# A change to a kernel

A Trainium2 kernel in Tile. Each change is traced through the code before it is run; then its result is given, and at the end why.

## The inputs

From the reference program:

~~~python
D_MODEL = 1024
BATCH = 1
SEQ = 2048
DEPTH = 1
CHUNK = 64
N_META = 16
N_MIXERS = 4
NORM_EPS = 1e-6
S5_GROUP = 16
S5_GROUPS = D_MODEL // S5_GROUP
S5_STATE = 64
S5_DT_MIN = 1e-3
S5_DT_MAX = 1e-1
RG_WIDTH = (4 * D_MODEL // 3) // 64 * 64
RG_BLOCKS = 16
RG_BLOCK = RG_WIDTH // RG_BLOCKS
RG_CONV = 4
RG_C = 8.0
SB_HEADS = 16
SB_HEAD_DIM = D_MODEL // SB_HEADS
SB_QBLOCK = 128
HG_HEADS = 8
HG_HEAD_DIM = D_MODEL // HG_HEADS
HG_BLOCK = math.gcd(CHUNK, N_META)
D_FF = (8 * D_MODEL // 3 + 127) // 128 * 128
FFN_CONV = 3
kernel_name = 'hybrid_streaming_encoder'
_first_inputs = setup_inputs
_narrow_inputs = setup_inputs
~~~

The reference program's inputs, by name, type and shape:

~~~text
x: float32 [1, 2048, 1024]
meta_tokens: float32 [16, 1024]
norm_mix: float32 [1, 1024]
norm_ffn: float32 [1, 1024]
s5_w_in: float32 [1, 1024, 1024]
s5_lam_re: float32 [1, 64, 64]
s5_lam_im: float32 [1, 64, 64]
s5_log_dt: float32 [1, 64]
s5_b_re: float32 [1, 64, 64, 16]
s5_b_im: float32 [1, 64, 64, 16]
s5_c_re: float32 [1, 64, 16, 64]
s5_c_im: float32 [1, 64, 16, 64]
s5_d: float32 [1, 1024]
s5_w_glu: float32 [1, 1024, 2048]
rg_w_in: float32 [0, 1024, 2688]
rg_conv_w: float32 [0, 4, 1344]
rg_conv_b: float32 [0, 1344]
rg_w_a: float32 [0, 16, 84, 84]
rg_b_a: float32 [0, 1344]
rg_w_i: float32 [0, 16, 84, 84]
rg_b_i: float32 [0, 1344]
rg_lambda: float32 [0, 1344]
rg_w_out: float32 [0, 1344, 1024]
sb_w_qkv: float32 [0, 1024, 3072]
sb_q_norm: float32 [0, 64]
sb_k_norm: float32 [0, 64]
sb_w_out: float32 [0, 1024, 1024]
hg_w_in: float32 [0, 1024, 4096]
hg_gamma: float32 [1, 1024]
hg_o_norm: float32 [0, 1024]
hg_w_out: float32 [0, 1024, 1024]
ffn_w_up: float32 [1, 1024, 5632]
ffn_conv_w: float32 [1, 3, 5632]
ffn_conv_b: float32 [1, 5632]
ffn_w_down: float32 [1, 2816, 1024]
~~~

## The kernel

This version passes the check below. Parts that the changes do not touch are left out, as marked.

~~~python
import itertools
import math
from contextlib import ExitStack
import concourse.bass as bass
import concourse.tile as tile
from concourse import mybir
from concourse.masks import make_identity
from concourse._compat import with_exitstack
F16 = mybir.dt.float16
F32 = mybir.dt.float32
AF = mybir.ActivationFunctionType
ALU = mybir.AluOpType
P = 128
D = 1024
DK = 8
T = 16
NCB = 8
G = 8
FF = 2816
NF = 22
EPS = 1e-6
WS = 16.0
YS = 0.25
GS = 64.0
AS = 1.0 / 16.0
def _split(v, bits):
    m, e = math.frexp(v)
    return math.ldexp(math.floor(m * 2.0 ** bits), e - bits)
TWO_PI = 2.0 * math.pi
CW1 = _split(TWO_PI, 10)
CW2 = _split(TWO_PI - CW1, 10)
CW3 = TWO_PI - CW1 - CW2
RND = 1.5 * 2.0 ** 23
PI_IN = 3.1415925
@with_exitstack
def tile_kernel(ctx: ExitStack, tc: tile.TileContext, x, meta, norm_mix, norm_ffn, w_in, lam_re, lam_im, log_dt,
                b_re, b_im, c_re, c_im, d_skip, w_glu, w_up, conv_w, conv_b, w_down, out):
    nc = tc.nc
    V, A, PE, PO, SY = nc.vector, nc.scalar, nc.tensor, nc.gpsimd, nc.sync
    x3 = x[0].rearrange("(k t) d -> t k d", t=T)
    o3 = out[0].rearrange("(k t) d -> t k d", t=T)
    const = ctx.enter_context(tc.tile_pool(name="const", bufs=1))
    dram = ctx.enter_context(tc.tile_pool(name="dram", bufs=1, space=bass.MemoryType.DRAM))
    ident = const.tile([P, P], F32, name="ident")
    make_identity(nc, ident)
    mhalf = const.tile([P, 1], F32, name="mhalf")
    V.memset(mhalf, -0.5)
    gains = const.tile([P, 16], F32, name="gains")
    cwt = const.tile([P, 4, 44], F32, name="cwt")
    yd = dram.tile([T, P, D], F32, name="yd")
    ymd = dram.tile([P, 2, NCB], F32, name="ymd")
    h1d = dram.tile([T, P, D], F32, name="h1d")
    def rstd_of(pool, ss, n, nm):
        ms = pool.tile([P, 1], F32, tag="ms", bufs=4, name=f"ms{nm}")
        PO.tensor_scalar(ms[:n], ss[:n], 1.0 / D, EPS, op0=ALU.mult, op1=ALU.add)
        r = pool.tile([P, 1], F32, tag="rs", bufs=4, name=f"rs{nm}")
        PO.tensor_tensor(r[:n], ms[:n], mhalf[:n], op=ALU.pow)
        return r
    def mm3(ps, sh, sl, mh, ml, first, last):
        PE.matmul(out=ps, lhsT=sh, rhs=mh, start=first, stop=False)
        PE.matmul(out=ps, lhsT=sh, rhs=ml, start=False, stop=False)
        PE.matmul(out=ps, lhsT=sl, rhs=mh, start=False, stop=last)
    ctx.enter_context(tc.manual_schedule())
    psum = ctx.enter_context(tc.tile_pool(name="psum", bufs=2, space=bass.MemoryType.PSUM))
    cl = ctx.enter_context(ExitStack())
    big = cl.enter_context(tc.tile_pool(name="big", bufs=1))
    gl = cl.enter_context(tc.tile_pool(name="gl", bufs=1))
    wg, yT, gps, wg_eng = [], {}, {}, [PO]
    def alloc_wg():
        wg.extend(big.tile([P, DK, 2 * D], F16, tag=f"big{i}", name=f"wg{i}") for i in range(2))
    def split_wg(i, pool, tag, bufs):
        dk, hh = divmod(i, 2)
        cs_ = slice(D * hh, D * hh + D)
        st = pool.tile([P, D], F32, tag=tag, bufs=bufs, name=f"gst{dk}_{hh}")
        PO.dma_start(out=st, in_=w_glu[0, dk * P:(dk + 1) * P, cs_])
        yield
        if wg_eng[0] is V:
            A.activation(wg[0][:, dk, cs_], st, AF.Copy, scale=GS)
            V.scalar_tensor_tensor(wg[1][:, dk, cs_], st, GS, wg[0][:, dk, cs_], op0=ALU.mult, op1=ALU.subtract)
        else:
            A.activation(st, st, AF.Copy, scale=GS)
            A.copy(wg[0][:, dk, cs_], st)
            PO.tensor_tensor(wg[1][:, dk, cs_], st, wg[0][:, dk, cs_], op=ALU.subtract)
    yts = {}
    def load_y(t, tile_of, d0=0, d1=DK):
        yts[t] = tile_of("yt", [P, D], F32, f"yt{t}_{d0}")
        SY.dma_start(out=yts[t][:, 0:P * (d1 - d0)], in_=yd[t, :, P * d0:P * d1])
    def prep_y(t, tile_of, d0=0, d1=DK):
        w = P * (d1 - d0)
        if t not in yT:
            yT[t] = gl.tile([P, 2, DK, P], F16, tag="yT", bufs=2, name=f"yT_{t}")
        yt = yts.pop(t)
        yh = [tile_of("yh", [P, D], F16, f"yh{t}_{d0}_{i}") for i in range(2)]
        A.activation(yh[0][:, 0:w], yt[:, 0:w], AF.Copy, scale=YS)
        V.scalar_tensor_tensor(yh[1][:, 0:w], yt[:, 0:w], YS, yh[0][:, 0:w], op0=ALU.mult, op1=ALU.subtract)
        for i in range(2):
            SY.dma_start_transpose(out=yT[t][:, i, d0:d1], in_=yh[i][:, 0:w])
    def glu_mm(t, d0=0, d1=DK):
        if t not in gps:
            tags = ("u", "u", "v", "v") if t % 2 == 0 else ("t", "t", "y", "y")
            gps[t] = [psum.tile([P, 512], F32, tag=tags[i], name=f"g{t}_{i}") for i in range(4)]
        for dk in range(d0, d1):
            for (a, b) in ((0, 0), (0, 1), (1, 0)):
                for o in range(4):
                    PE.matmul(out=gps[t][o], lhsT=yT[t][:, a, dk], rhs=wg[b][:, dk, 512 * o:512 * o + 512],
                              start=(dk == 0 and a + b == 0), stop=(dk == DK - 1 and a == 1))
    with ExitStack() as c2:
        ld = c2.enter_context(tc.tile_pool(name="ld", bufs=2, side="right"))
        s5 = c2.enter_context(tc.tile_pool(name="s5", bufs=1, side="right"))
        hnT = [big.tile([P, DK, T, P], F16, tag=f"big{i}", name=f"hnT{i}") for i in range(2)]
        hmT = [big.tile([P, DK, T], F16, name=f"hmT{i}") for i in range(2)]
        hl = s5.tile([P, 2, 2, D], F16, tag="yf", name="hl")
        junk = s5.tile([P, D], F32, tag="Toep", name="junk")
        xslots = {}
        def load_x(r, eng):
            if r == T:
                xt = s5.tile([P, D], F32, tag="tmp", name="xm")
            elif r < 3 or r >= 13:
                tag, bufs = (("S", 2), ("S", 2), ("Z", 1))[r if r < 3 else r - 13]
                xt = s5.tile([P, D], F32, tag=tag, bufs=bufs, name=f"xt{r}")
            else:
                if r % 2:
                    tag, bufs = (("Win", 1), ("CA", 2), ("CA", 2), ("U", 2), ("U", 2))[(r - 3) // 2]
                    xslots[r // 2] = s5.tile([P, 2, D], F32, tag=tag, bufs=bufs, name=f"xs{r}")
                xt = xslots[(r - 1) // 2 if r % 2 == 0 else r // 2][:, 1 - r % 2]
            n = P if r < T else T
            eng.dma_start(out=xt[:n], in_=x3[T - 1 - r] if r < T else meta)
            return xt
        def norm_a(r, xt):
            n = P if r < T else T
            ss = ld.tile([P, 1], F32, tag="ss", bufs=4, name=f"ss{r}")
            A.activation(junk[:n], xt[:n], AF.Square, accum_out=ss[:n])
            return rstd_of(ld, ss, n, f"a{r}")
        def norm_b(r, xt, rs):
            n = P if r < T else T
            hi, lo = hl[:n, r % 2, 0], hl[:n, r % 2, 1]
            A.activation(hi, xt[:n], AF.Copy, scale=rs[:n])
            V.scalar_tensor_tensor(lo, xt[:n], rs[:n], hi, op0=ALU.mult, op1=ALU.subtract)
            for t, s in zip(hnT if r < T else hmT, (hi, lo)):
                SY.dma_start_transpose(out=t[:, :, r, :] if r < T else t, in_=s)
        NG = NCB * G
        pre = s5.tile([P, NG, T + 1], F32, name="pre")
        pim = s5.tile([P, NG, T + 1], F32, name="pim")
        coef = s5.tile([P, 4, NG], F32, name="coef")
        asc = s5.tile([P, 7, 2, 32], F32, name="asc")
        sgn = const.tile([P, 1], F32, name="sgn")
        eye = const.tile([P, T], F32, name="eye")
        ddg = s5.tile([P, NCB, T], F32, name="ddg")
        def setup_load():
            gst = ld.tile([16, P], F32, tag="gst", bufs=1, name="gst")
            SY.dma_start(out=gst[0:8], in_=norm_mix[0].rearrange("(a p) -> a p", p=P))
            SY.dma_start(out=gst[8:16], in_=norm_ffn[0].rearrange("(a p) -> a p", p=P))
            return gst
        def setup(gst):
            tg = psum.tile([P, 512], F32, tag="t", name="tg")
            PE.transpose(out=tg[:, 0:16], in_=gst, identity=ident[:16, :16])
            V.tensor_scalar(gains[:, 0:8], tg[:, 0:8], WS, None, op0=ALU.mult)
            V.tensor_copy(gains[:, 8:16], tg[:, 8:16])
        def zero_kd():
            zero = ld.tile([P, 7 * T], F32, tag="zero", bufs=1, name="zero")
            V.memset(zero, 0.0)
            for i in range(2):
                SY.dma_start(out=kd[i].rearrange("h g x -> (h g) x")[:, 0:7 * T], in_=zero)
        def params():
            V.memset(sgn[0:64], 1.0)
            V.memset(sgn[64:128], -1.0)
            lst = ld.tile([64, 2, 2, 64], F32, tag="lst", bufs=1, name="lst")
# ... lines 168 to 170 left out
            ldt = ld.tile([64, 1], F32, tag="ldt", bufs=1, name="ldt")
            A.dma_start(out=ldt, in_=log_dt.rearrange("a g -> g a"))
            def tmp(nm):
                t = ld.tile([P, NG], F32, tag=f"q_{nm}", bufs=1, name=f"q_{nm}")
                return t
            ee, mag, n, s, hs, co, abm = (tmp(v) for v in ("ee", "mag", "n", "s", "hs", "co", "abm"))
            V.memset(ee, math.e)
            dt = ld.tile([64, 1], F32, tag="dt", bufs=1, name="dt")
# ... lines 179 to 181 left out
            zst = ld.tile([64, 2, 2, 64], F32, tag="zst", bufs=1, name="zst")
            V.tensor_scalar(zst, lst, dt, None, op0=ALU.mult)
            yield
            lam = ld.tile([P, 4, NG], F32, tag="lam", bufs=1, name="lam")
            tl = psum.tile([P, 4, NG], F32, tag="t", name="tl")
# ... lines 187 to 192 left out
            dcol = ld.tile([P, NCB], F32, tag="dcol", bufs=1, name="dcol")
# ... lines 194 to 239 left out
            while m < T:
# ... lines 241 to 244 left out
                w = [s5.tile([P, 2, NG, 8], F32, tag="wit", bufs=2, name=f"pw{m}_{i}") for i in range(2)]
# ... lines 246 to 254 left out
            ta = psum.tile([P, 512], F32, tag="t", name="ta")
# ... lines 256 to 261 left out
            for l in range(6):
                r0, i0 = asc[:, l, 0], asc[:, l, 1]
                t3 = ld.tile([P, 32], F32, tag="t3", bufs=1, name=f"t3_{l}")
                t4 = ld.tile([P, 32], F32, tag="t4", bufs=1, name=f"t4_{l}")
# ... lines 266 to 271 left out
        kd = [dram.tile([T, G, 23 * T], F32, name=f"kd{i}") for i in range(2)]
        ud = [dram.tile([T, P, P + 1], F32, name=f"ud{i}") for i in range(3)]
        wv = w_in[0].rearrange("(dk p) n -> p dk n", p=P)
        wt, U = {}, {}
        def load_win(cb):
            if 0 < cb < 3:
                st = s5.tile([P, DK, P], F32, tag="wit", bufs=2, name=f"wst{cb}")
            else:
                st = ld.tile([P, DK, P], F32, tag="wst", bufs=1, name=f"wst{cb}")
            SY.dma_start(out=st, in_=wv[:, :, cb * P:(cb + 1) * P])
            return st
        def split_win(cb, st):
            wp = ld.tile([P, 2, DK, 16, 8], F16, tag="win", bufs=3, name=f"win{cb}")
            ws = [wp[:, i] for i in range(2)]
            for dk in range(DK):
                src = st[:, dk].rearrange("p (g h) -> p h g", h=16)
                A.activation(ws[0][:, dk], src, AF.Copy, scale=gains[:, dk:dk + 1])
                V.scalar_tensor_tensor(ws[1][:, dk], src, gains[:, dk:dk + 1], ws[0][:, dk], op0=ALU.mult,
                                       op1=ALU.subtract)
                yield
            wt[cb] = [t.rearrange("p dk h g -> p dk (h g)") for t in ws]
        um = {}
        ump = {}
        def emit_u_meta(cbs):
            ps = psum.tile([P, len(cbs), T], F32, tag="t", name=f"um{cbs[0]}")
            for i, cb in enumerate(cbs):
                wh, wl = wt[cb]
                for dk in range(DK):
                    mm3(ps[:, i], wh[:, dk], wl[:, dk], hmT[0][:, dk], hmT[1][:, dk], dk == 0, dk == DK - 1)
                ump[cb] = ps[:, i]
        def evict_u_meta(cb):
            um[cb] = s5.tile([P, T], F32, tag="um", bufs=3, name=f"ums{cb}")
            A.activation(um[cb], ump.pop(cb)[:, ::-1], AF.Copy, scale=1.0 / WS)
# ... lines 305 to 307 left out
        def emit_u(cb, q, part=None, w=1, tag=0, dks=range(DK)):
            wh, wl = wt[cb]
            if (cb, q) not in ups:
                ups[cb, q] = psum.tile([P, 4, P], F32, tag=utags[tag], name=f"u{cb}_{q}")
            ps = ups[cb, q]
            r = slice(0, 4) if part is None else slice(part, part + w)
            rr = slice(4 * q + r.start, 4 * q + r.stop)
            for dk in dks:
                mm3(ps[:, r], wh[:, dk], wl[:, dk], hnT[0][:, dk, rr], hnT[1][:, dk, rr], dk == 0, dk == DK - 1)
        def evict_u(cb, q):
            if cb not in um:
                if cb not in ump:
                    emit_u_meta([cb])
                evict_u_meta(cb)
            tag = "us" if cb > 2 or len(done) > 11 else ("us", "us", "sta", "stb")[len(done) % 4]
            us = s5.tile([P, 4, P + 1], F32, tag=tag, bufs=2 if tag == "us" else 1, name=f"us{cb}_{q}")
            PO.tensor_copy(us[:, :, 0:1], um[cb][:, 4 * q:4 * q + 4].unsqueeze(2))
            A.activation(us[:, :, 1:P + 1], ups.pop((cb, q)), AF.Copy, scale=1.0 / WS)
            SY.dma_start(out=ud[cb % 3][4 * q:4 * q + 4].rearrange("r c k -> c r k"), in_=us)
            done.add((cb, q))
        def load_u(cb):
            U[cb] = s5.tile([P, 2, G, P + 1], F32, tag="U", bufs=2, name=f"U{cb}")
            for f in range(2):
                SY.dma_start(out=U[cb][:, f], in_=ud[cb % 3][8 * f:8 * f + 8].rearrange(
                    "r (h g) k -> (r h) g k", g=G))
        Win, CA, Toep, Bb, Z, S, WI, CS, KS = {}, {}, {}, {}, {}, {}, {}, {}, {}
        def load_bc(cb, eng=PO):
            gs = slice(G * cb, G * cb + G)
            xs = []
            for i in range(2):
                t = s5.tile([P, G, T], F32, tag=f"X{i}", name=f"X{i}_{cb}")
                for c, b in enumerate((b_re, b_im) if i == 0 else (b_im, b_re)):
                    eng.dma_start(out=t[64 * c:64 * c + 64], in_=b[0, gs].rearrange("g p h -> p g h"))
                xs.append(t)
            ct = s5.tile([P, 3, 64], F32, tag="ct", name=f"ct{cb}")
            for i, cc in enumerate((c_re, c_im, c_re)):
                eng.dma_start(out=ct[:, i], in_=cc[0, gs].rearrange("g h p -> (g h) p"))
            return xs, ct
        def gen_b(cb, xs):
            gs = slice(G * cb, G * cb + G)
            cf = [coef[:, i, gs].unsqueeze(2).to_broadcast([P, G, T]) for i in range(4)]
            bb = s5.tile([P, G + 1, T], F32, tag="bb", bufs=2, name=f"bb{cb}")
            bs = s5.tile([P, G, T], F32, tag="bs", name=f"bs{cb}")
            t1 = s5.tile([P, G, T], F32, tag="bt1", name=f"bt1_{cb}")
            t2 = s5.tile([P, G, T], F32, tag="bt2", name=f"bt2_{cb}")
# ... lines 353 to 366 left out
            for f in range(2):
                wit = s5.tile([P, G, 8, T], F32, tag="wit", bufs=2, name=f"wit{cb}_{f}")
                tm = s5.tile([P, G, 8, T], F32, tag="tmp", name=f"wtm{cb}_{f}")
# ... lines 370 to 379 left out
        def transp(cb):
            win = s5.tile([P, 2, G, P], F32, tag="Win", name=f"Win{cb}")
            for f in range(2):
                for gq in range(2):
                    pt = psum.tile([P, 4, P], F32, tag="t", name=f"wt{cb}_{f}_{gq}")
                    for i in range(4):
                        PE.transpose(out=pt[:, i], in_=WI[cb][f][:, 4 * gq + i].rearrange("p a b -> p (a b)"),
                                     identity=ident)
                    A.copy(win[:, f, 4 * gq:4 * gq + 4], pt)
            Win[cb] = win
        def transp_c(cb, ct):
            pc = psum.tile([P, 2, P], F32, tag="t", name=f"pc{cb}")
            for i in range(2):
                PE.transpose(out=pc[:, i], in_=ct[:, i:i + 2].rearrange("p a b -> p (a b)"), identity=ident)
            cs = s5.tile([P, 2, G, T], F32, tag="cs", name=f"cs{cb}")
            A.activation(cs[:, 0].rearrange("p a b -> p (a b)"), pc[:, 0], AF.Copy, scale=sgn)
            A.activation(cs[:, 1].rearrange("p a b -> p (a b)"), pc[:, 1], AF.Copy, scale=-1.0)
            CS[cb] = cs
        def gen_c(cb):
            cs = CS[cb]
            ca = s5.tile([P, G, T + 1, T], F32, tag="CA", bufs=2, name=f"CA{cb}")
            sh = [P, 4, T + 1, T]
            for gh in range(2):
                g4 = slice(4 * gh, 4 * gh + 4)
                gg = slice(G * cb + 4 * gh, G * cb + 4 * gh + 4)
                tm = s5.tile([P, 4, T + 1, T], F32, tag="tmp", name=f"ctm{cb}_{gh}")
                V.tensor_tensor(ca[:, g4], pre[:, gg].unsqueeze(3).to_broadcast(sh),
                                cs[:, 0, g4].unsqueeze(2).to_broadcast(sh), op=ALU.mult)
                yield
                V.tensor_tensor(tm, pim[:, gg].unsqueeze(3).to_broadcast(sh),
                                cs[:, 1, g4].unsqueeze(2).to_broadcast(sh), op=ALU.mult)
                yield
                V.tensor_tensor(ca[:, g4], ca[:, g4], tm, op=ALU.add)
                yield
            CA[cb] = ca
        def emit_k(cb):
            ca = CA[cb]
            kp = psum.tile([P, 2, 256], F32, tag="t", name=f"kp{cb}")
            bf = Bb[cb].rearrange("p g h -> p (g h)")
            for b in range(2):
                for i in range(4):
                    g = 4 * b + i
                    PE.matmul(out=kp[32 * i:32 * i + 32, b], lhsT=bf[:, 16 * g:16 * g + 32],
                              rhs=ca[:, g, 0:T].rearrange("p a b -> p (a b)"), start=True, stop=False)
                for i in range(4):
                    g = 4 * b + i
                    w = min(32, P - 16 * g)
                    PE.matmul(out=kp[32 * i:32 * i + w, b, 0:T], lhsT=ident[:, 16 * g:16 * g + w], rhs=ddg[:, cb],
                              start=False, stop=True)
            ks = s5.tile([P, 2, 256], F32, tag="ks", name=f"ks{cb}")
            A.copy(ks, kp)
            k_ = kd[cb % 2]
            for i in range(4):
                SY.dma_start(out=k_.rearrange("h (b i) x -> i h b x", i=4)[i, :, :, 7 * T:],
                             in_=ks[32 * i:32 * i + 16])
        def load_toep(cb):
            k_ = kd[cb % 2]
            tp = s5.tile([P, G, 256], F32, tag="Toep", name=f"Toep{cb}")
            for r in range(8):
                SY.dma_start(out=tp[16 * r:16 * r + 16], in_=k_[:, :, 16 * r:16 * r + 256])
            Toep[cb] = tp
        def emit_v(cb, tag="v"):
            s = s5.tile([P, 4, 2, P], F32, tag="S", bufs=2, name=f"S{cb}")
            for q2 in range(2):
                vp = psum.tile([P, 2, 2, P], F32, tag=tag, name=f"vp{cb}_{q2}")
                for q in range(2):
                    for c in range(2):
                        for f in range(2):
                            for e in range(2):
                                g = 4 * q2 + 2 * q + e
                                PE.matmul(out=vp[64 * e:64 * e + 64, q, c],
                                          lhsT=Win[cb][:, f, g, 64 * c:64 * c + 64], rhs=U[cb][:, f, g, 0:P],
                                          start=(f == 0), stop=(f == 1))
                A.copy(s[:, 2 * q2:2 * q2 + 2].rearrange("p a b c -> p (a b c)"),
                       vp.rearrange("p a b c -> p (a b c)"))
            S[cb] = s
        def cstep(cb, l, dst, src, n, nm):
# ... lines 457 to 459 left out
            ta = s5.tile([P, 4, 2, 64], F32, tag="sta", name=f"sta{nm}")
            tb = s5.tile([P, 4, 2, 64], F32, tag="stb", name=f"stb{nm}")
            V.tensor_tensor(ta[:, :, :, :n], s[:, :, :, src], fr, op=ALU.mult)
            V.tensor_tensor(tb[:, :, :, :n], s[:, :, :, src], fi, op=ALU.mult)
            yield
            V.tensor_tensor(s[:, :, :, dst], s[:, :, :, dst], ta[:, :, :, :n], op=ALU.add)
            yield
            V.tensor_tensor(s[:, :, 0, dst], s[:, :, 0, dst], tb[:, :, 1, :n], op=ALU.subtract)
            V.tensor_tensor(s[:, :, 1, dst], s[:, :, 1, dst], tb[:, :, 0, :n], op=ALU.add)
            yield
        def scan(cb):
            for l in range(3):
                st = 1 << l
                n = P // (2 * st)
                yield from cstep(cb, l, slice(2 * st - 1, P, 2 * st), slice(st - 1, P - st, 2 * st), n, f"{cb}u{l}")
            for k in range(4):
                dd = 1 << k
                n = 16 - dd
                yield from cstep(cb, 3 + k, slice(8 * dd + 7, P, 8), slice(7, P - 8 * dd, 8), n, f"{cb}k{k}")
            for l in (2, 1, 0):
                st = 1 << l
                n = P // (2 * st) - 1
                yield from cstep(cb, l, slice(3 * st - 1, P, 2 * st), slice(2 * st - 1, P - st, 2 * st), n,
                                 f"{cb}d{l}")
        def emit_z(cb):
            z = s5.tile([P, G, P], F32, tag="Z", name=f"Z{cb}")
            for c in range(2):
                for e in range(2):
                    SY.dma_start(out=z.rearrange("p (q e) k -> p e q k", e=2)[64 * c:64 * c + 64, e],
                                 in_=S[cb][64 * e:64 * e + 64, :, c])
            Z[cb] = z
        def emit_y(cb, mid=None):
            u, tp, ca, z = U[cb], Toep[cb], CA[cb], Z[cb]
            mp = psum.tile([P, 2], F32, tag="y", name=f"mp{cb}")
            for b in range(2):
                for f in range(2):
                    c0 = 224 if f == 0 else 96
                    for i in range(4):
                        g = 4 * b + i
                        PE.matmul(out=mp[32 * i:32 * i + 32, b:b + 1], lhsT=tp[:, g, c0:c0 + 32],
                                  rhs=u[:, 1 - f, g, 0:1], start=(f == 0), stop=(f == 1))
            mf = s5.tile([P, 2], F32, tag="mf", name=f"mf{cb}")
            A.activation(mf, mp, AF.Gelu_apprx_tanh)
            SY.dma_start(out=ymd[:, :, cb], in_=mf)
            yf = s5.tile([P, T, G, T], F32, tag="yf", name=f"yf{cb}")
            for gp in range(4):
                yp = psum.tile([P, 2, 256], F32, tag="y", name=f"yp{cb}_{gp}")
                for i in range(2):
                    g = 2 * gp + i
                    PE.matmul(out=yp[:, i], lhsT=u[:, 1, g, 1:P + 1], rhs=tp[:, g], start=True, stop=False)
                    PE.matmul(out=yp[:, i, P:256], lhsT=u[:, 0, g, 1:P + 1], rhs=tp[:, g, 0:P], start=False, stop=False)
                    PE.matmul(out=yp[:, i], lhsT=z[:, g], rhs=ca[:, g, 1:T + 1].rearrange("p a b -> p (a b)"),
                              start=False, stop=True)
                A.activation(yf[:, :, 2 * gp:2 * gp + 2].rearrange("p t g h -> p g t h"),
                             yp.rearrange("p g (t h) -> p g t h", h=T), AF.Gelu_apprx_tanh)
                if mid:
                    mid(gp)
            SY.dma_start(out=yd[0:T, :, cb * P:(cb + 1) * P].rearrange("t k c -> k t c"),
                         in_=yf.rearrange("p t g h -> p t (g h)"))
        def drive(*gens):
            gens = list(gens)
            while gens:
                for g in list(gens):
                    if next(g, 0) == 0:
                        gens.remove(g)
        cst = s5.tile([44, 4, P], F32, tag="ks", name="cst")
        def load_cst():
            for i in range(4):
                src = conv_w[0, i] if i < 3 else conv_b[0]
                SY.dma_start(out=cst[:, i], in_=src.rearrange("(a p) -> a p", p=P))
        par = params()
        seq = [0, 1, T] + list(range(2, T))
        xt, na = {}, {}
        xt[0] = load_x(0, SY)
        ws = {0: load_win(0)}
        gst = setup_load()
        next(par)
        for r in seq[1:3]:
            xt[r] = load_x(r, SY)
        ws[1] = load_win(1)
        xt[2] = load_x(2, SY)
        ws[2] = load_win(2)
        xt[3] = load_x(3, SY)
        next(par)
        na[0] = norm_a(0, xt[0])
# ... lines 545 to 551 left out
        for i, r in enumerate(seq):
            if i + 2 < len(seq):
                r2 = seq[i + 2]
                na[r2] = norm_a(r2, xt[r2])
            norm_b(r, xt.pop(r), na.pop(r))
            if i + 5 < len(seq):
                xt[seq[i + 5]] = load_x(seq[i + 5], A)
            if i < 3:
                drive(split_win(i, ws.pop(i)))
            if r == 5:
                bc = load_bc(0, SY)
            if r == 6:
                zero_kd()
# ... lines 565 to 567 left out
            for e in plan.get(r, ()):
                if e == "s":
                    for cb in range(min(3, r + 1)):
                        for part in range(r + 1) if r == cb else (r,):
                            emit_u(cb, 0, part=part, tag=cb)
                elif e == "u":
# ... lines 574 to 590 left out
                elif e[0] == "m":
                    emit_u(int(e[1]), int(e[2]), tag=int(e[3]))
                else:
                    evict_u(int(e[1]), int(e[2]))
        quads = [(cb, q) for cb in range(3, NCB) for q in range(4)]
# ... lines 596 to 598 left out
        tcv = psum.tile([P, 4, 44], F32, tag="t", name="tcv")
        for i in range(4):
            PE.transpose(out=tcv[:, i], in_=cst[:, i], identity=ident[:44, :44])
        V.tensor_scalar(cwt[:, 0:3], tcv[:, 0:3], 1.0 / GS, None, op0=ALU.mult)
        V.tensor_copy(cwt[:, 3], tcv[:, 3])
        bcn = load_bc(1)
        wgs = []
        NY = (5, 7)
        def s5_tile(kind, shape, dt, nm):
            if kind == "yt" and nm[2] == "0":
                return ld.tile(shape, dt, tag="wst", bufs=1, name=nm)
            tag, bufs = ("us", 2) if kind == "yh" else ("U", 2)
            return s5.tile(shape, dt, tag=tag, bufs=bufs, name=nm)
        def wg_load(i):
            wgs.append(split_wg(i, ld, "win", 3))
            next(wgs[i])
        def wg_split(i0, i1, eng=PO):
            for i in range(i0, i1):
                wg_eng[0] = eng
                next(wgs[i], 0)
                if i + 3 < 16:
                    wg_load(i + 3)
        for p in range(NCB - 1):
# ... lines 622 to 624 left out
            def uq(i, dks=range(DK)):
                if i < len(take):
                    emit_u(*take[i], dks=dks)
                    if DK - 1 in dks:
                        evict_u(*take[i])
            ct = bcn[1]
            if pen:
                alloc_wg()
                for i in range(3):
                    wg_load(i)
                load_y(0, s5_tile, 0, NY[0])
            fills = [gen_c(p), gen_b(p + 1, bcn[0])]
            if wn < NCB:
                fills.append(split_win(wn, load_win(wn)))
                wn += 1
            if p:
                emit_y(p - 1)
            if pen:
                fills.append(prep_y(0, s5_tile, 0, NY[0]) for _ in range(1))
            fills = itertools.chain(*fills)
            for _ in range(4):
# ... lines 646 to 654 left out
            transp(p + 1)
            uq(2, range(0, 4))
            if pen:
                wg_split(0, 2)
                glu_mm(0, 0, 1)
            emit_v(p + 1, "t" if pen else "v")
            if p + 2 < NCB:
                bcn = load_bc(p + 2)
            uq(2, range(4, DK))
            uq(3)
        p = NCB - 1
        drive(gen_c(p))
        wg_split(2, 4)
        emit_k(p)
        glu_mm(0, 1, 2)
        drive(scan(p))
        emit_y(p - 1, lambda i: wg_split(4 + i, 5 + i))
        load_toep(p)
        emit_z(p)
        load_y(1, s5_tile, 0, NY[1])
        wg_split(8, 10)
        glu_mm(0, 2, NY[0])
        emit_y(p)
        prep_y(1, s5_tile, 0, NY[1])
        for i in range(10, 16):
            wg_split(i, i + 1, V)
    hn2 = ctx.enter_context(tc.tile_pool(name="hn2", bufs=1, side="right"))
    h2T = [hn2.tile([P, DK, T, P], F16, name=f"h2T{i}") for i in range(2)]
    m2T = hn2.tile([P, DK, 4], F16, name="m2T")
    fw = ctx.enter_context(tc.tile_pool(name="fw", bufs=2, side="right"))
    wseq = []
    for kb in range(2):
        wseq += [("u", f + NF * ab) for f in range(NF) for ab in range(2)]
        wseq += [("d", f) for r in range(2) for f in range(NF)]
    wst, whl = {}, {}
    def w_load(i):
        if i < len(wseq):
            kind, c = wseq[i]
            wst[i] = fw.tile([P, D], F32, tag="wst", name=f"fst{i}")
            if kind == "u":
                SY.dma_start(out=wst[i].rearrange("p (dk n) -> p dk n", n=P),
                             in_=w_up[0].rearrange("(dk p) n -> p dk n", p=P)[:, :, c * P:(c + 1) * P])
            else:
                SY.dma_start(out=wst[i], in_=w_down[0, c * P:(c + 1) * P])
    def w_split(i):
        if i < len(wseq):
            w_load(i + 1)
            st = wst.pop(i)
            t = fw.tile([P, 2, D], F16, tag="whl", bufs=3, name=f"fhl{i}")
            A.activation(t[:, 0], st, AF.Copy, scale=GS)
            V.scalar_tensor_tensor(t[:, 1], st, GS, t[:, 0], op0=ALU.mult, op1=ALU.subtract)
            whl[i] = t
    with ExitStack() as c3:
        gp = c3.enter_context(tc.tile_pool(name="gp", bufs=2, side="right"))
        x2 = {}
        def load_x2(t):
            if t < T:
                x2[t] = gp.tile([P, D], F32, tag="x2", name=f"x2_{t}")
                PO.dma_start(out=x2[t], in_=x3[t])
        def glu_post(t):
            pt, xt = gps.pop(t), x2.pop(t)
            sg = gp.tile([P, D], F32, tag="sg", bufs=1, name=f"sg{t}")
            h1 = gp.tile([P, D], F32, tag="h1", name=f"h1_{t}")
            ss = gp.tile([P, 1], F32, tag="ss", name=f"ss2_{t}")
            for o in range(2):
                cs_ = slice(512 * o, 512 * o + 512)
                A.activation(sg[:, cs_], pt[2 + o], AF.Sigmoid, scale=1.0 / (GS * YS))
                V.scalar_tensor_tensor(sg[:, cs_], pt[o], 1.0 / (GS * YS), sg[:, cs_], op0=ALU.mult, op1=ALU.mult)
                V.tensor_tensor(h1[:, cs_], sg[:, cs_], xt[:, cs_], op=ALU.add)
            SY.dma_start(out=h1d[t], in_=h1)
            A.activation(sg, h1, AF.Square, accum_out=ss)
            rs = rstd_of(gp, ss, P, f"b{t}")
            hn = gp.tile([P, D], F32, tag="hn", bufs=1, name=f"hn{t}")
            hl = gp.tile([P, 2, D], F16, tag="hl", name=f"hl{t}")
            V.scalar_tensor_tensor(hn, h1, rs, gfr, op0=ALU.mult, op1=ALU.mult)
            A.copy(hl[:, 0], hn)
            V.tensor_tensor(hl[:, 1], hn, hl[:, 0], op=ALU.subtract)
            for i in range(2):
                SY.dma_start_transpose(out=h2T[i][:, :, t, :], in_=hl[:, i])
        ytm, xm = (gp.tile(sh, F32, tag=nm, bufs=1, name=nm) for sh, nm in (([P, 2, DK], "ytm"), ([16, P], "xm")))
        def meta_load():
            for b in range(2):
                for tt in range(2):
                    SY.dma_start(out=ytm[64 * b:64 * b + 64, tt],
                                 in_=ymd.rearrange("(i t h) b cb -> b t i h cb", t=2, h=16)[b, tt])
            SY.dma_start(out=xm, in_=meta[14:16].rearrange("t (c p) -> (t c) p", p=P))
        def glu_meta():
            ym = gp.tile([P, DK, 2, 2], F16, tag="ym", bufs=1, name="ym")
            ytr = ytm.rearrange("p t c -> p c t")
            A.activation(ym[:, :, 0], ytr, AF.Copy, scale=YS)
            V.scalar_tensor_tensor(ym[:, :, 1], ytr, YS, ym[:, :, 0], op0=ALU.mult, op1=ALU.subtract)
            pm = psum.tile([P, 16, 4], F32, tag="u", name="gm")
            for o in range(16):
                for dk in range(DK):
                    PE.matmul(out=pm[:, o], lhsT=wg[0][:, dk, P * o:P * o + P],
                              rhs=ym[:, dk].rearrange("p a t -> p (a t)"), start=dk == 0, stop=False)
                for dk in range(DK):
                    PE.matmul(out=pm[:, o, 0:2], lhsT=wg[1][:, dk, P * o:P * o + P], rhs=ym[:, dk, 0], start=False,
                              stop=dk == DK - 1)
            px = psum.tile([P, 16], F32, tag="v", name="pxm")
            PE.transpose(out=px, in_=xm, identity=ident[:16, :16])
            gm = gp.tile([P, 16, 4], F32, tag="gms", bufs=1, name="gms")
            A.activation(gm, pm, AF.Copy, scale=1.0 / (GS * YS))
            gs = gp.tile([P, 16, 2], F32, tag="gss", bufs=1, name="gss")
            V.tensor_tensor(gs, gm[:, :, 0:2], gm[:, :, 2:4], op=ALU.add)
            hm = gp.tile([P, DK, 2], F32, tag="hm", bufs=1, name="hm")
            sq = gp.tile([P, DK, 2], F32, tag="sq", bufs=1, name="sqm")
            A.activation(sq, gs[:, 8:16], AF.Sigmoid)
            V.tensor_tensor(hm, gs[:, 0:8], sq, op=ALU.mult)
            V.tensor_tensor(hm, hm, px.rearrange("p (t c) -> p c t", t=2), op=ALU.add)
            V.tensor_tensor(sq, hm, hm, op=ALU.mult)
            sm = gp.tile([P, 2], F32, tag="sm", bufs=1, name="sm")
            V.tensor_reduce(sm, sq.rearrange("p c t -> p t c"), axis=mybir.AxisListType.X, op=ALU.add)
            one = gp.tile([P, P], F32, tag="sg", bufs=1, name="one")
            V.memset(one, 1.0)
            pr = psum.tile([P, 2], F32, tag="v", name="prm")
            PE.matmul(out=pr, lhsT=one, rhs=sm, start=True, stop=True)
            rm = gp.tile([P, 2], F32, tag="rm", bufs=1, name="rm")
            V.tensor_scalar(rm, pr, 1.0 / D, EPS, op0=ALU.mult, op1=ALU.add)
            PO.tensor_tensor(rm, rm, mhalf.to_broadcast([P, 2]), op=ALU.pow)
            V.tensor_tensor(hm, hm, rm.unsqueeze(1).to_broadcast([P, DK, 2]), op=ALU.mult)
            V.tensor_tensor(hm, hm, gains[:, 8:16].unsqueeze(2).to_broadcast([P, DK, 2]), op=ALU.mult)
            A.copy(m2T[:, :, 0:2], hm)
            V.tensor_tensor(m2T[:, :, 2:4], hm, m2T[:, :, 0:2], op=ALU.subtract)
        def gp_tile(kind, shape, dt, nm):
            return gp.tile(shape, dt, tag=kind, name=nm)
        gfr = gp.tile([P, D], F32, tag="gfr", bufs=1, name="gfr")
        PO.dma_start(out=gfr, in_=norm_ffn.to_broadcast([P, D]))
        for t in range(2):
            load_y(t, gp_tile, NY[t], DK)
        load_x2(0)
        load_x2(1)
        glu_mm(1, 0, NY[1])
        for t in range(2):
            prep_y(t, gp_tile, NY[t], DK)
        load_y(2, gp_tile)
        for t in range(2):
            glu_mm(t, NY[t], DK)
        prep_y(2, gp_tile)
        load_y(3, gp_tile)
        meta_load()
        glu_post(0)
        for t in range(1, T):
            if t + 1 < T:
                load_x2(t + 1)
                if t > 1:
                    prep_y(t + 1, gp_tile)
                    if t + 2 < T:
                        load_y(t + 2, gp_tile)
            glu_post(t)
            if t + 1 < T:
                glu_mm(t + 1)
            if t == 2:
                glu_meta()
            if t == T - 2:
                w_load(0)
                w_split(0)
    cl.close()
    fa = ctx.enter_context(tc.tile_pool(name="fa", bufs=1))
    fp = ctx.enter_context(tc.tile_pool(name="fp", bufs=2, side="right"))
    act = [fa.tile([P, NF, T, 64], F16, name=f"act{i}") for i in range(2)]
    halo = fa.tile([P, 44, 2], F32, name="halo")
    tagc = itertools.cycle("uuvvttyy")
    hus, pus = {}, {}
    def up_mm(kb, i, hf):
        kind, c = wseq[i]
        w = whl[i].rearrange("p a (dk n) -> p a dk n", n=P)
        pp = psum.tile([P, 8, 64], F32, tag=next(tagc), name=f"pu{i}_{hf}")
        js, ks_ = slice(8 * hf, 8 * hf + 8), slice(64 * kb, 64 * kb + 64)
        for dk in range(DK):
            mm3(pp, w[:, 0, dk], w[:, 1, dk], h2T[0][:, dk, js, ks_], h2T[1][:, dk, js, ks_], dk == 0, dk == DK - 1)
        pus[i, hf] = pp
    def up_halo(kb, i, hu):
        c = wseq[i][1]
        w = whl[i].rearrange("p a (dk n) -> p a dk n", n=P)
        pm = psum.tile([P, 4], F32, tag=next(tagc), name=f"pm{i}")
        for dk in range(DK):
            PE.matmul(out=pm, lhsT=w[:, 0, dk], rhs=m2T[:, dk], start=dk == 0, stop=False)
        for dk in range(DK):
            PE.matmul(out=pm[:, 0:2], lhsT=w[:, 1, dk], rhs=m2T[:, dk, 0:2], start=False, stop=dk == DK - 1)
        t4 = fp.tile([P, 4], F32, tag="t4", name=f"t4_{i}")
        A.copy(t4, pm)
        PO.tensor_tensor(hu[:, 0:2, 0], t4[:, 0:2], t4[:, 2:4], op=ALU.add)
    def up_conv(kb, i, hu):
        c = wseq[i][1]
        ab = c // NF
        y = fp.tile([P, T, 64], F32, tag=f"y{ab}", bufs=1, name=f"y{i}")
        for hf in range(2):
            o = slice(8 * hf, 8 * hf + 8)
            pp = pus.pop((i, hf))
            A.copy(hu[:, 2 + 8 * hf:10 + 8 * hf], pp)
            A.activation(y[:, o], pp, AF.Identity, bias=cwt[:, 3, c:c + 1], scale=cwt[:, 2, c:c + 1])
        A.copy(hu[:, 0:2, 1:64], hu[:, 16:18, 0:63])
        if kb == 0:
            PO.tensor_copy(halo[:, c], hu[:, 16:18, 63])
        V.scalar_tensor_tensor(y, hu[:, 1:17], cwt[:, 1, c:c + 1], y, op0=ALU.mult, op1=ALU.add)
        V.scalar_tensor_tensor(y, hu[:, 0:16], cwt[:, 0, c:c + 1], y, op0=ALU.mult, op1=ALU.add)
        if ab == 0:
            A.activation(y, y, AF.Silu)
        return y
    wi = 0
    for kb in range(2):
        late = []
        def up_act(f, ya, yb):
            V.scalar_tensor_tensor(yb, ya, AS, yb, op0=ALU.mult, op1=ALU.mult)
            A.copy(act[0][:, f], yb)
            V.tensor_tensor(act[1][:, f], yb, act[0][:, f], op=ALU.subtract)
        def up_rest(i):
            c = wseq[i][1]
            hu = fp.tile([P, 18, 64], F32, tag=f"hu{c // NF}", bufs=1, name=f"hu{i}")
            if kb == 0:
                up_halo(kb, i, hu)
            else:
                PO.tensor_copy(hu[:, 0:2, 0], halo[:, c])
            whl.pop(i)
            return up_conv(kb, i, hu)
        ys = []
        n0 = 0
        if kb == 0:
            n0 = 2
            for i in range(n0):
                if i:
                    w_split(i)
                up_mm(kb, i, 0)
        for n in range(2 * NF):
            i = wi + n
            if n + 1 >= n0:
                w_split(i + 1)
            for hf in range(n < n0, 2):
                up_mm(kb, i, hf)
            ys.append(up_rest(i))
            if n % 2:
                if n < 2 * NF - 1:
                    up_act(n // 2, *ys)
                else:
                    late = ys
                ys = []
        wi += 2 * NF
        for r in range(2):
            po = [psum.tile([P, 512], F32, tag="uuvvttyy"[i], name=f"po{kb}_{r}_{i}") for i in range(8)]
            hr = {}
            def load_hr(t4):
                j0 = 8 * r + 2 * t4
                hr[t4] = fp.tile([P, D], F32, tag="hr", bufs=4, name=f"hr{kb}_{r}_{t4}")
                for jj in range(2):
                    PO.dma_start(out=hr[t4][64 * jj:64 * jj + 64], in_=h1d[j0 + jj, 64 * kb:64 * kb + 64])
            for t4 in range(4):
                load_hr(t4)
            def down_mm(f, t4, n2):
                w = whl[wi + f]
                js = slice(8 * r + 2 * t4, 8 * r + 2 * t4 + 2)
                a0, a1 = (act[i][:, f, js].rearrange("p a b -> p (a b)") for i in range(2))
                cs_ = slice(512 * n2, 512 * n2 + 512)
                mm3(po[2 * t4 + n2], a0, a1, w[:, 0, cs_], w[:, 1, cs_], f == 0, f == NF - 1)
            for f in range(NF - 2):
                w_split(wi + f + 1)
                if f == 0 and late:
                    up_act(NF - 1, *late)
                    late = []
                for t4 in range(4):
                    for n2 in range(2):
                        down_mm(f, t4, n2)
                whl.pop(wi + f)
            w_split(wi + NF - 1)
            for t4 in range(4):
                for n2 in range(2):
                    for f in range(NF - 2, NF):
                        down_mm(f, t4, n2)
                if t4 == 0:
                    w_split(wi + NF)
            wi += NF
            for t4 in range(4):
                j0 = 8 * r + 2 * t4
                h = hr.pop(t4)
                for n2 in range(2):
                    cs_ = slice(512 * n2, 512 * n2 + 512)
                    V.scalar_tensor_tensor(h[:, cs_], po[2 * t4 + n2], 1.0 / (GS * AS), h[:, cs_], op0=ALU.mult,
                                           op1=ALU.add)
                for jj in range(2):
                    A.dma_start(out=o3[j0 + jj, 64 * kb:64 * kb + 64], in_=h[64 * jj:64 * jj + 64])
_INS = ['x', 'meta_tokens', 'norm_mix', 'norm_ffn', 's5_w_in', 's5_lam_re', 's5_lam_im', 's5_log_dt', 's5_b_re',
        's5_b_im', 's5_c_re', 's5_c_im', 's5_d', 's5_w_glu', 'ffn_w_up', 'ffn_conv_w', 'ffn_conv_b', 'ffn_w_down']
_OUTS = [((1, 2048, 1024), 'float32')]
def kernel(**inputs):
# ... lines 939 to 945 left out
    for name in _INS:
        a = _np.ascontiguousarray(inputs[name])
        arrays[f"in_{name}_dram"] = a
        args.append(nc.dram_tensor(f"in_{name}_dram", a.shape, _mybir.dt.from_np(a.dtype), kind="ExternalInput").ap())
    for i, (shape, dtype) in enumerate(_OUTS):
        dt = _mybir.dt.from_np(_np.dtype(dtype))
        args.append(nc.dram_tensor(f"out_{i}_dram", shape, dt, kind="ExternalOutput").ap())
    with _tile.TileContext(nc) as tc:
        tile_kernel(tc, *args)
    r = _run(nc, [arrays], core_ids=[0])
    got = tuple(r.results[0][f"out_{i}_dram"] for i in range(len(_OUTS)))
    return got[0]
~~~

## The check

Each version is built for the chip and then run in the instruction-level simulator with its race detector on. The run must end, and the outputs must be finite and agree with the reference within bounds. A version can fail by a data race, a semaphore race, a deadlock, NaN or inf, wrong values, a read of memory that it has not written, or a refusal by the build. The simulator fills memory that was never written with NaN and refuses most reads of bytes that still belong to an earlier tile. Tile gives a tile its slot at its first write; tiles of one tag take their slots in the order in which the code first writes them, while other ready work may be reordered; a deadlock over slots is found when the kernel is built. The race detector takes semaphore waits and drains, with what follows from them, as order. Queue order serves between TensorE's matmuls and transposes, except in the row-tile case below; on another engine it does not order a compute instruction's write after an earlier compute instruction's read, whatever the distance. It also counts as data races, when nothing orders them, two engines on one PSUM bank and 32-partition quadrant, reads included; two matmuls from different row tiles of one tiling mode into one bank and quadrant; and two Pool instructions in which different Q7 cores both read or both write the same 16 partitions, the cores being counted from each operand's start partition. A wait on an engine's compute instruction covers its earlier compute instructions. Most reads of SBUF or PSUM bytes last written under another tensor's name are refused, padding included.

## Change 1, to the kernel above

~~~diff
--- before.py
+++ after.py
@@ -75,7 +75,7 @@
         PO.dma_start(out=st, in_=w_glu[0, dk * P:(dk + 1) * P, cs_])
         yield
         if wg_eng[0] is V:
-            A.activation(wg[0][:, dk, cs_], st, AF.Copy, scale=GS)
+            V.tensor_scalar(wg[0][:, dk, cs_], st, GS, None, op0=ALU.mult)
             V.scalar_tensor_tensor(wg[1][:, dk, cs_], st, GS, wg[0][:, dk, cs_], op0=ALU.mult, op1=ALU.subtract)
         else:
             A.activation(st, st, AF.Copy, scale=GS)
@@ -85,13 +85,16 @@
     def load_y(t, tile_of, d0=0, d1=DK):
         yts[t] = tile_of("yt", [P, D], F32, f"yt{t}_{d0}")
         SY.dma_start(out=yts[t][:, 0:P * (d1 - d0)], in_=yd[t, :, P * d0:P * d1])
-    def prep_y(t, tile_of, d0=0, d1=DK):
+    def prep_y(t, tile_of, d0=0, d1=DK, eng=A):
         w = P * (d1 - d0)
         if t not in yT:
             yT[t] = gl.tile([P, 2, DK, P], F16, tag="yT", bufs=2, name=f"yT_{t}")
         yt = yts.pop(t)
         yh = [tile_of("yh", [P, D], F16, f"yh{t}_{d0}_{i}") for i in range(2)]
-        A.activation(yh[0][:, 0:w], yt[:, 0:w], AF.Copy, scale=YS)
+        if eng is A:
+            A.activation(yh[0][:, 0:w], yt[:, 0:w], AF.Copy, scale=YS)
+        else:
+            V.tensor_scalar(yh[0][:, 0:w], yt[:, 0:w], YS, None, op0=ALU.mult)
         V.scalar_tensor_tensor(yh[1][:, 0:w], yt[:, 0:w], YS, yh[0][:, 0:w], op0=ALU.mult, op1=ALU.subtract)
         for i in range(2):
             SY.dma_start_transpose(out=yT[t][:, i, d0:d1], in_=yh[i][:, 0:w])
@@ -500,7 +503,7 @@
                                   rhs=u[:, 1 - f, g, 0:1], start=(f == 0), stop=(f == 1))
             mf = s5.tile([P, 2], F32, tag="mf", name=f"mf{cb}")
             A.activation(mf, mp, AF.Gelu_apprx_tanh)
-            SY.dma_start(out=ymd[:, :, cb], in_=mf)
+            A.dma_start(out=ymd[:, :, cb], in_=mf)
             yf = s5.tile([P, T, G, T], F32, tag="yf", name=f"yf{cb}")
             for gp in range(4):
                 yp = psum.tile([P, 2, 256], F32, tag="y", name=f"yp{cb}_{gp}")
@@ -514,7 +517,7 @@
                              yp.rearrange("p g (t h) -> p g t h", h=T), AF.Gelu_apprx_tanh)
                 if mid:
                     mid(gp)
-            SY.dma_start(out=yd[0:T, :, cb * P:(cb + 1) * P].rearrange("t k c -> k t c"),
+            A.dma_start(out=yd[0:T, :, cb * P:(cb + 1) * P].rearrange("t k c -> k t c"),
                          in_=yf.rearrange("p t g h -> p t (g h)"))
         def drive(*gens):
             gens = list(gens)
@@ -605,9 +608,9 @@
         wgs = []
         NY = (5, 7)
         def s5_tile(kind, shape, dt, nm):
-            if kind == "yt" and nm[2] == "0":
+            if kind == "yt" and nm == "yt0_0":
                 return ld.tile(shape, dt, tag="wst", bufs=1, name=nm)
-            tag, bufs = ("us", 2) if kind == "yh" else ("U", 2)
+            tag, bufs = ("us", 2) if kind == "yh" else ("U", 2) if nm[2] == "1" else ("S", 2)
             return s5.tile(shape, dt, tag=tag, bufs=bufs, name=nm)
         def wg_load(i):
             wgs.append(split_wg(i, ld, "win", 3))
@@ -655,8 +658,7 @@
             transp(p + 1)
             uq(2, range(0, 4))
             if pen:
-                wg_split(0, 2)
-                glu_mm(0, 0, 1)
+                wg_split(0, 3)
             emit_v(p + 1, "t" if pen else "v")
             if p + 2 < NCB:
                 bcn = load_bc(p + 2)
@@ -664,20 +666,22 @@
             uq(3)
         p = NCB - 1
         drive(gen_c(p))
-        wg_split(2, 4)
         emit_k(p)
-        glu_mm(0, 1, 2)
+        glu_mm(0, 0, 1)
+        wg_split(3, 6)
         drive(scan(p))
-        emit_y(p - 1, lambda i: wg_split(4 + i, 5 + i))
+        emit_y(p - 1)
         load_toep(p)
         emit_z(p)
+        glu_mm(0, 1, 3)
         load_y(1, s5_tile, 0, NY[1])
-        wg_split(8, 10)
-        glu_mm(0, 2, NY[0])
+        load_y(0, s5_tile, NY[0], NY[1])
+        wg_split(6, 12, V)
         emit_y(p)
-        prep_y(1, s5_tile, 0, NY[1])
-        for i in range(10, 16):
-            wg_split(i, i + 1, V)
+        glu_mm(0, 3, NY[0])
+        prep_y(1, s5_tile, 0, NY[1], V)
+        prep_y(0, s5_tile, NY[0], NY[1], V)
+        wg_split(12, 16, V)
     hn2 = ctx.enter_context(tc.tile_pool(name="hn2", bufs=1, side="right"))
     h2T = [hn2.tile([P, DK, T, P], F16, name=f"h2T{i}") for i in range(2)]
     m2T = hn2.tile([P, DK, 4], F16, name="m2T")
@@ -686,7 +690,7 @@
     for kb in range(2):
         wseq += [("u", f + NF * ab) for f in range(NF) for ab in range(2)]
         wseq += [("d", f) for r in range(2) for f in range(NF)]
-    wst, whl = {}, {}
+    wst, whl, wdone = {}, {}, set()
     def w_load(i):
         if i < len(wseq):
             kind, c = wseq[i]
@@ -697,7 +701,8 @@
             else:
                 SY.dma_start(out=wst[i], in_=w_down[0, c * P:(c + 1) * P])
     def w_split(i):
-        if i < len(wseq):
+        if i < len(wseq) and i not in wdone:
+            wdone.add(i)
             w_load(i + 1)
             st = wst.pop(i)
             t = fw.tile([P, 2, D], F16, tag="whl", bufs=3, name=f"fhl{i}")
@@ -765,9 +770,11 @@
             V.tensor_tensor(sq, hm, hm, op=ALU.mult)
             sm = gp.tile([P, 2], F32, tag="sm", bufs=1, name="sm")
             V.tensor_reduce(sm, sq.rearrange("p c t -> p t c"), axis=mybir.AxisListType.X, op=ALU.add)
-            one = gp.tile([P, P], F32, tag="sg", bufs=1, name="one")
+            return hm, sm
+        def glu_meta2(hm, sm):
+            one = gp.tile([P, P], F32, tag="hn", bufs=1, name="one")
             V.memset(one, 1.0)
-            pr = psum.tile([P, 2], F32, tag="v", name="prm")
+            pr = psum.tile([P, 2], F32, tag="t", name="prm")
             PE.matmul(out=pr, lhsT=one, rhs=sm, start=True, stop=True)
             rm = gp.tile([P, 2], F32, tag="rm", bufs=1, name="rm")
             V.tensor_scalar(rm, pr, 1.0 / D, EPS, op0=ALU.mult, op1=ALU.add)
@@ -781,15 +788,16 @@
         gfr = gp.tile([P, D], F32, tag="gfr", bufs=1, name="gfr")
         PO.dma_start(out=gfr, in_=norm_ffn.to_broadcast([P, D]))
         for t in range(2):
-            load_y(t, gp_tile, NY[t], DK)
+            load_y(t, gp_tile, NY[1], DK)
         load_x2(0)
         load_x2(1)
-        glu_mm(1, 0, NY[1])
         for t in range(2):
-            prep_y(t, gp_tile, NY[t], DK)
+            glu_mm(t, NY[0] * (1 - t), NY[1])
+        for t in range(2):
+            prep_y(t, gp_tile, NY[1], DK)
         load_y(2, gp_tile)
         for t in range(2):
-            glu_mm(t, NY[t], DK)
+            glu_mm(t, NY[1], DK)
         prep_y(2, gp_tile)
         load_y(3, gp_tile)
         meta_load()
@@ -801,14 +809,18 @@
                     prep_y(t + 1, gp_tile)
                     if t + 2 < T:
                         load_y(t + 2, gp_tile)
+            if t == 4:
+                glu_meta2(*ms)
+            if t == 3:
+                ms = glu_meta()
+            if t == T - 1:
+                w_split(0)
+                w_split(1)
             glu_post(t)
             if t + 1 < T:
                 glu_mm(t + 1)
-            if t == 2:
-                glu_meta()
             if t == T - 2:
                 w_load(0)
-                w_split(0)
     cl.close()
     fa = ctx.enter_context(tc.tile_pool(name="fa", bufs=1))
     fp = ctx.enter_context(tc.tile_pool(name="fp", bufs=2, side="right"))
@@ -873,13 +885,11 @@
         if kb == 0:
             n0 = 2
             for i in range(n0):
-                if i:
-                    w_split(i)
+                w_split(i + 1)
                 up_mm(kb, i, 0)
         for n in range(2 * NF):
             i = wi + n
-            if n + 1 >= n0:
-                w_split(i + 1)
+            w_split(i + 2)
             for hf in range(n < n0, 2):
                 up_mm(kb, i, hf)
             ys.append(up_rest(i))
@@ -907,7 +917,7 @@
                 cs_ = slice(512 * n2, 512 * n2 + 512)
                 mm3(po[2 * t4 + n2], a0, a1, w[:, 0, cs_], w[:, 1, cs_], f == 0, f == NF - 1)
             for f in range(NF - 2):
-                w_split(wi + f + 1)
+                w_split(wi + f + 2)
                 if f == 0 and late:
                     up_act(NF - 1, *late)
                     late = []
@@ -915,13 +925,11 @@
                     for n2 in range(2):
                         down_mm(f, t4, n2)
                 whl.pop(wi + f)
-            w_split(wi + NF - 1)
+            w_split(wi + NF)
             for t4 in range(4):
                 for n2 in range(2):
                     for f in range(NF - 2, NF):
                         down_mm(f, t4, n2)
-                if t4 == 0:
-                    w_split(wi + NF)
             wi += NF
             for t4 in range(4):
                 j0 = 8 * r + 2 * t4
@@ -932,6 +940,7 @@
                                            op1=ALU.add)
                 for jj in range(2):
                     A.dma_start(out=o3[j0 + jj, 64 * kb:64 * kb + 64], in_=h[64 * jj:64 * jj + 64])
+            w_split(wi + 1)
 _INS = ['x', 'meta_tokens', 'norm_mix', 'norm_ffn', 's5_w_in', 's5_lam_re', 's5_lam_im', 's5_log_dt', 's5_b_re',
         's5_b_im', 's5_c_re', 's5_c_im', 's5_d', 's5_w_glu', 'ffn_w_up', 'ffn_conv_w', 'ffn_conv_b', 'ffn_w_down']
 _OUTS = [((1, 2048, 1024), 'float32')]
~~~

### Trace

**1. Hunks, in order.**
- `split_wg` V branch: the high half `wg[0]` goes from ACT to `V.tensor_scalar`.
- `prep_y`: gains `eng`; with V, `yh[0]` comes from `V.tensor_scalar`.
- `emit_y`: the `ymd` and `yd` stores move from SY to ACT queues.
- `s5_tile`: `yt0_0` in "wst", `yt1_*` in "U", other yt in "S".
- Tail of the S5 phase: `wg_split` and `glu_mm` ranges move; an extra `load_y(0, 5, 7)` and `prep_y(0, 5, 7)`.
- `w_split`: a `wdone` set; calls run one further ahead (tag "whl", 3 slots; "wst", 2 slots).
- `glu_meta` splits in two; `one` moves from tag "sg" to "hn", `prm` from PSUM "v" to "t"; calls at t = 3 and t = 4.
- GLU prologue: the first `glu_mm` ranges end, and the other ranges start, at `NY[1]` = 7 for both t.

**2. Operands of the V forms.** `V.tensor_scalar(wg[0][:, dk, cs_], st, GS, None, op0=ALU.mult)` reads fp32 SBUF and writes fp16 SBUF; the following `scalar_tensor_tensor` reads `st` and `wg[0]`, both starting at partition 0. The Trainium skill's VectorE page warns that a same-engine read-after-write needs a semaphore; both go through tiles, whose dependencies are tracked, so the wait is emitted. The arithmetic is the same: fp16 of 64·st, then the remainder. `eng is A` compares local names bound once, so identity holds. Legal.

**3. `wg_split` against `wg_load`.** In the p = 6 pass, `wg_load` 0, 1, 2 fill three "win" slots. `wg_split(0, 3)`: i = 0 splits gst 0 and loads gst 3 into its slot; i = 2 loads gst 5. `wg_split(3, 6)` loads 6..8. `wg_split(6, 12, V)` sets `wg_eng[0]` before `next`, so gens 6..11 take the V branch, loading 9..14. `wg_split(12, 16, V)` loads 15 at i = 12 and nothing after. Every load from 3 on reuses the slot of a split already issued, so no circular wait arises there between Pool's DMA and VectorE.

**4. Are the wg columns written before each `glu_mm`?** Chunk dk needs splits 2dk and 2dk+1.
- `glu_mm(0, 0, 1)` needs 0, 1; done 0..2.
- `glu_mm(0, 1, 3)` needs 2..5; done 0..5.
- `glu_mm(0, 3, 5)` needs 6..9; done 0..11.
- Later `glu_mm(0, 5, 7)` needs 10..13, `glu_mm(1, 0, 7)` needs 0..13, the 7..8 calls need 14, 15; all sixteen are issued by then.

For t = 0 the chunks are 0, 1–2, 3–4, 5–6, 7: each once. For t = 1: 0–6 and 7. `start` is set only at dk = 0, and each of the four outputs has its own bank, so no other group clears its bits.

**5. Does a wg write overtake reads of hnT in the shared "big" slots?** Split 2 now precedes `uq(2, range(4, DK))` in the p = 6 pass. The lines filling `take` are left out; but splits 0 and 1 already stood there in the passing code, and they alone replace both tiles' slots, so split 2 adds no new first write.

**6. yT and yt contents.** `load_y(0, s5_tile, 5, 7)` reads `yd[0, :, 640:896]`, blocks 5 and 6. `emit_y(6)` stands before it; its store is now on ACT, the load on SY. The DMA page says queue order is no substitute for a completion wait; `yd` is a pool tile in DRAM, so the read-after-write is tracked and the wait inserted. `load_y(1, 0, 7)` reads columns 0..895, blocks 0..6. Block 7 is read by the later `load_y(t, gp_tile, 7, DK)`, after `emit_y(7)`. `yts[0]` was popped by the first `prep_y(0)` before being refilled, so no entry is lost.

**7. Slots for those tiles.** "yt0_5"[2] is "0", giving "S": slots hold S6 and S7, each 4·2·128·4 = 4096 B, exactly `[P, D]` fp32. yt0_5 takes S6's slot, whose last readers are the `emit_z(6)` DMAs. `yt1_0` takes U6's slot, last read by PE in `emit_y(6)`, already issued. `emit_y(7)` reads U7 and Z7, untouched. The yh tiles use "us" (2 slots, 2064 B against 2048 B): yh1_0 twice, then yh0_5 twice after the first transposes. VectorE waits on SY, SY on earlier VectorE work; does that close a cycle? SY's earlier entries are Toep7, Z7 and the yt loads, which need `scan(7)` and `emit_y(6)`, all earlier in every queue. No cycle. Only columns 0:w are written and read.

**8. ACT-issued stores.** `A.dma_start(out=ymd[:, :, cb], in_=mf)` follows ACT's own write of mf; the yf store follows ACT's last Gelu. The next yf write waits for a DMA issued earlier on the same queue. These are plain copies, not transposes, so transposes stay on SY alone and the two-stream corruption cannot occur. The yf store has 128·16 runs, far under the descriptor limit.

**9. PSUM for GLU.** gps[0] holds u, u, v, v from its first write after `emit_k(7)`; later tiles there are y tiles from `emit_y`. gps[1] takes t, t, y, y once kp and yp are evicted. At t = 3, before `glu_post(3)`: gps[2] (u, v) was consumed at t = 2, gps[3] holds t and y. `pm` in "u" and `px` in "v" are read inside `glu_meta` before `glu_mm(4)` wants u, v. At t = 4 gps[3] has been consumed, so `prm` in "t" is free, and VectorE reads it before `glu_mm(5)`. `ms` is bound at t = 3, used at t = 4.

**10. `one` in "hn".** hn3's readers, the ACT copy and the VectorE subtract, precede; hn4 comes after in `glu_post(4)`. `V.memset(one, 1.0)` writes all 128×128 values that PE reads. hm and sm have tags of their own, with no second allocation. m2T is filled long before `up_halo`.

**11. `w_split` run by hand.** After t = 14: `w_load(0)`. At t = 15: split 0 (load 1), split 1 (load 2, in fst0's slot after its split). kb = 0 prelude: split 1 is skipped, split 2 fills the third slot. n = 0: split 2 skipped; `up_rest(0)` ends fhl0's use. n = 1: split 3 takes that slot. Middle n = 20: split 22 takes the slot of 19, already finished. n = 43: split 45.

Down, wi = 44: f = 0 split 46 in 43's slot; f = 19 split 65 in 62's; then split 66 in 63's; live are 64, 65, 66. wi = 66, `w_split(67)` takes 64's slot after all `down_mm`. r = 1: f = 0 split 68 in 65's; the end gives 88 and 89. kb = 1 starts with 88, 89 present and splits 90. Last: f = 19 split 175; 176 and 177 are stopped by `i < len(wseq)` with length 176. Indices are consecutive, so `wst.pop(i)` always finds its entry; never more than three are live.

**12. Weighing.** No fault emerges. The riskiest new access is yt0_5 in an S slot, fed from `yd` across two queues; the "S" tag with `bufs` 2 and the code order of `emit_z(6)` and `emit_y(6)` before it close it. The three-deep whl use is exact but released in time. Lines left out (`take`, `plan`, `utags`) are not altered. The forecast is that the version passes.

Verdict before the run: it passes the check (chance of passing: 89 in 100).

### Result

The version passed the check.

## Why change 1 passed

A near version deadlocked:

~~~text
DeadlockException: Deadlock detected!
Tile prm_5285 (needed by I-5286, InstMatmult from kernel.py::778) is waiting for a slot of tag 'v' of pool 'psum' (bufs=2); all of that tag's slots are held by g4_2_5185, g4_3_5186.
If the tiles on a line above must be live at the same time, raise bufs= for their tag or give some of them another tag.
  line 963, in kernel: with _tile.TileContext(nc) as tc:
~~~

From that version to this one:

~~~diff
--- before.py
+++ after.py
@@ -775,5 +775,5 @@
             one = gp.tile([P, P], F32, tag="hn", bufs=1, name="one")
             V.memset(one, 1.0)
-            pr = psum.tile([P, 2], F32, tag="v", name="prm")
+            pr = psum.tile([P, 2], F32, tag="t", name="prm")
             PE.matmul(out=pr, lhsT=one, rhs=sm, start=True, stop=True)
             rm = gp.tile([P, 2], F32, tag="rm", bufs=1, name="rm")
@@ -810,4 +810,6 @@
                     if t + 2 < T:
                         load_y(t + 2, gp_tile)
+            if t == 4:
+                glu_meta2(*ms)
             if t == 3:
                 ms = glu_meta()
@@ -818,6 +820,4 @@
             if t + 1 < T:
                 glu_mm(t + 1)
-            if t == 3:
-                glu_meta2(*ms)
             if t == T - 2:
                 w_load(0)
@@ -931,6 +931,4 @@
                     for f in range(NF - 2, NF):
                         down_mm(f, t4, n2)
-                if t4 == 0:
-                    w_split(wi + NF + 1)
             wi += NF
             for t4 in range(4):
@@ -943,4 +941,5 @@
                 for jj in range(2):
                     A.dma_start(out=o3[j0 + jj, 64 * kb:64 * kb + 64], in_=h[64 * jj:64 * jj + 64])
+            w_split(wi + 1)
 _INS = ['x', 'meta_tokens', 'norm_mix', 'norm_ffn', 's5_w_in', 's5_lam_re', 's5_lam_im', 's5_log_dt', 's5_b_re',
         's5_b_im', 's5_c_re', 's5_c_im', 's5_d', 's5_w_glu', 'ffn_w_up', 'ffn_conv_w', 'ffn_conv_b', 'ffn_w_down']
~~~

The easiest place to break is the bank for `prm`. The code enters `tc.manual_schedule()`, and the deadlock fits each engine keeping the written order there (inferred; no printed text states it); a PSUM tile takes its slot at its first write. In the near version `glu_meta2(*ms)` ran at t = 3 after `glu_mm(4)`, with `tag="v"`. Even t gives `("u", "u", "v", "v")`, so g4_2 and g4_3 held both "v" slots, as the message says; it names the waiting tile and its holders. Only `glu_post(4)` reads them, and it is written later. `V.tensor_scalar(rm, pr, ...)` and `A.copy(m2T[:, :, 0:2], hm)` stand before it on VectorE and ScalarE and need `prm`, so the wait closes a cycle.

Here `pr` has `tag="t"`. g3_0 and g3_1 held "t" and were read by `glu_post(3)`; g5 takes "t" only in `glu_mm(5)`, after the call at t = 4. The call's new place alone would not free "v": before `glu_post(4)` g4 still holds it (not run). In the passing kernel `prm` used "v" safely because the whole of `glu_meta()` ran at t = 2, after `glu_mm(3)`, which holds "t" and "y". The slot rule comes from the check's text and the message, the tags from the code.

On a chip. No chip run of this version is shown, and a pass in the simulator leaves that open.

The trace in hindsight. Step 9 decided it: g3 is consumed at t = 3, so "t" is free at t = 4, and `prm` is read before `glu_mm(5)`. It also places `pm` and `px` before `glu_mm(4)`. Step 12 ranks yt0_5 as the riskiest access instead, though the near run shows that the slot of `prm` was the tight place. Steps 5 and 7 leaned on left-out lines: how `take` is filled, and the call of `emit_z(6)`. The pass settles this doubt for the simulator. The counts of step 11 recompute: 176 entries, 88 and 89 ready before kb = 1, three live at most.

To carry over. When a block that uses a PSUM tile is moved within a loop whose tags alternate by parity, list which tiles hold each tag at the new place and whether their readers are written before or after it.
